# A change to a kernel

A Trainium2 kernel in raw Bass. Each change is traced through the code before it is run; then its result is given, and at the end why.

## The inputs

From the reference program:

~~~python
D_MODEL = 1024
BATCH = 1
SEQ = 512
DEPTH = 4
DEC_BATCH = 1
DEC_SEQ = 32
PAST_LEN = 256
CHUNK = 64
EPS = 1e-6
NEG_INF = -1e30
MIXER_PATTERN = ('gla', 'band_attn', 'rglru')
GLA_HEADS = 4
GLA_DK = D_MODEL // 2 // GLA_HEADS
GLA_DV = D_MODEL // GLA_HEADS
GLA_GATE_RANK = 16
GLA_GATE_TAU = 16.0
GLA_IN = 2 * GLA_HEADS * GLA_DK + 2 * GLA_HEADS * GLA_DV
ATT_HEADS = 16
ATT_DH = D_MODEL // ATT_HEADS
ATT_PREV_CHUNKS = 8
ATT_BAND = ATT_PREV_CHUNKS * CHUNK
ATT_MAX_REL = 128
LRU_WIDTH = ((4 * D_MODEL // 3 + 255) // 256) * 256
LRU_BLOCKS = 16
LRU_BLOCK = LRU_WIDTH // LRU_BLOCKS
CONV_WIDTH = 4
LRU_C = 8.0
D_FF = ((8 * D_MODEL // 3 + 255) // 256) * 256
kernel_name = 'hybrid_streaming_encoder_step'
~~~

The reference program's inputs, by name, type and shape:

~~~text
x_prompt: float32 [1, 512, 1024]
x_sample: float32 [1, 32, 1024]
state_l0_gla: float32 [1, 4, 128, 256]
cache_l1_k: float32 [1, 256, 16, 64]
cache_l1_v: float32 [1, 256, 16, 64]
state_l2_h: float32 [1, 1536]
state_l2_conv: float32 [1, 3, 1536]
state_l3_gla: float32 [1, 4, 128, 256]
l0_norm_mix: float32 [1024]
l0_gla_w_in: float32 [1024, 3072]
l0_gla_w_gate_a: float32 [1024, 16]
l0_gla_w_gate_b: float32 [16, 512]
l0_gla_b_gate: float32 [512]
l0_gla_head_norm: float32 [256]
l0_gla_w_out: float32 [1024, 1024]
l0_norm_ffn: float32 [1024]
l0_ffn_w_in: float32 [1024, 5632]
l0_ffn_w_out: float32 [2816, 1024]
l1_norm_mix: float32 [1024]
l1_att_w_qkv: float32 [1024, 3072]
l1_att_rel_bias: float32 [16, 257]
l1_att_w_out: float32 [1024, 1024]
l1_norm_ffn: float32 [1024]
l1_ffn_w_in: float32 [1024, 5632]
l1_ffn_w_out: float32 [2816, 1024]
l2_norm_mix: float32 [1024]
l2_lru_w_in: float32 [1024, 3072]
l2_lru_conv_w: float32 [4, 1536]
l2_lru_conv_b: float32 [1536]
l2_lru_w_rgate: float32 [16, 96, 96]
l2_lru_b_rgate: float32 [1536]
l2_lru_w_igate: float32 [16, 96, 96]
l2_lru_b_igate: float32 [1536]
l2_lru_lambda: float32 [1536]
l2_lru_w_out: float32 [1536, 1024]
l2_norm_ffn: float32 [1024]
l2_ffn_w_in: float32 [1024, 5632]
l2_ffn_w_out: float32 [2816, 1024]
l3_norm_mix: float32 [1024]
l3_gla_w_in: float32 [1024, 3072]
l3_gla_w_gate_a: float32 [1024, 16]
l3_gla_w_gate_b: float32 [16, 512]
l3_gla_b_gate: float32 [512]
l3_gla_head_norm: float32 [256]
l3_gla_w_out: float32 [1024, 1024]
l3_norm_ffn: float32 [1024]
l3_ffn_w_in: float32 [1024, 5632]
l3_ffn_w_out: float32 [2816, 1024]
final_norm: float32 [1024]
~~~

## The kernel

This version passes the check below. Parts that the changes do not touch are left out, as marked.

~~~python
from contextlib import ExitStack
import concourse.bass as bass
from concourse import mybir
F32 = mybir.dt.float32
F32R = mybir.dt.float32r
U32 = mybir.dt.uint32
ALU = mybir.AluOpType
ACT = mybir.ActivationFunctionType
AX = mybir.AxisListType
ds = bass.ds
P = 128
D_MODEL, SEQ, DEC_SEQ, PAST = 1024, 512, 32, 256
TOK = SEQ + DEC_SEQ
HALF = TOK // 2
XT = D_MODEL // P
# ... lines 16 to 21 stand in the diff
VT = GLA_DV // P
ATT_HEADS, ATT_DH, MAX_REL = 16, 64, 128
PAIRS = ATT_HEADS // 2
# ... lines 25 to 28 left out
ALL, SAMPLE = slice(0, P), slice(P - DEC_SEQ, P)
PAIR_STEPS = 3 * XT
WARM_UP = 23
SUM_AT, SPREAD_AT = 6, 2
# ... lines 33 to 58 left out
KMAX = 12
VEC_A = [("l0_norm_mix", XT), ("l0_norm_ffn", XT), ("l1_norm_mix", XT), ("l1_norm_ffn", XT),
# ... lines 61 to 63 left out
VEC_B = [("l2_lru_conv_b", LT), ("l2_lru_b_rgate", LT), ("l2_lru_b_igate", LT), ("l2_lru_lambda", LT),
         ("state_l2_h", LT), ("l2_lru_conv_w", CONV_W * LT)]
VEC_C = [("state_l2_conv", CPAD * LT)]
def columns(vectors):
    at, out = 0, {}
# ... lines 69 to 72 left out
COL_A, ROWS_A = columns(VEC_A)
COL_B, ROWS_B = columns(VEC_B)
COL_C, ROWS_C = columns(VEC_C)
# ... lines 76 to 79 left out
    at, base = 0, {}
# ... lines 81 to 86 left out
def encoder_step(nc, d, o, layers=4):
    base, total_blocks = schedule(layers)
    stat_of, n_stat = {}, 0
# ... lines 90 to 98 left out
    with ctx:
        def sb(name, shape, dt=F32, c=ctx):
            return c.enter_context(nc.sbuf_tensor(name, shape, dt))
        def sem(name):
            return ctx.enter_context(nc.semaphore(name))
        x = sb("x", [P, XT, TOK])
        xg_hi = sb("xg_hi", [P, XT, TOK], F32R)
        xg_lo = sb("xg_lo", [P, XT, TOK], F32R)
        raw = [sb(f"raw{s}", [P, KMAX, P]) for s in range(2)]
        w_hi = [sb(f"w_hi{s}", [P, KMAX, P], F32R) for s in range(2)]
        w_lo = [sb(f"w_lo{s}", [P, KMAX, P], F32R) for s in range(2)]
        ident = sb("ident", [P, P])
        mean_x = sb("mean_x", [P, 1])
        mean_h = sb("mean_h", [P, P])
        eps = sb("eps", [P, 1])
        vec_a = sb("vec_a", [P, ROWS_A])
        vec_b = sb("vec_b", [P, ROWS_B])
        vec_c = sb("vec_c", [P, ROWS_C])
# ... lines 117 to 121 left out
        rstd = sb("rstd", [P, TOK])
# ... lines 123 to 131 left out
        def make_start(a):
            return dict(x_rows=a("x_rows", [P, QT + 1, D_MODEL]), vec_rows=a("vec_rows", [P, 3, P]),
# ... lines 134 to 137 left out
            return dict(h_hi=a("h_hi", [P, FH, TOK], F32R), h_lo=a("h_lo", [P, FH, TOK], F32R),
                        g=a("ffn_g", [P, TOK]), sg=a("ffn_sg", [P, TOK]), u=a("ffn_u", [P, TOK]))
        def make_gla(a):
# ... lines 141 to 151 stand in the diff
                     y_hi=a("gla_y_hi", [P, XT, TOK], F32R))
            with ExitStack() as c:
                b["on"] = sb("gla_on", [P, XT, TOK], F32, c)
            b["y_lo"] = a("gla_y_lo", [P, XT, TOK], F32R)
            return b
        def make_att(a):
            b = {n: [a(f"att_{n}{c}", [P, TOK]) for c in range(2)] for n in ("q", "k", "v")}
            b.update(y_hi=a("att_y_hi", [P, XT, TOK], F32R), y_lo=a("att_y_lo", [P, XT, TOK], F32R),
# ... lines 160 to 181 left out
        ST, FF, GL, AT, LR, EN = (with_region(m) for m in
                                  (make_start, make_ffn, make_gla, make_att, make_lru, make_end))
        slot = [ctx.enter_context(nc.psum_tensor(f"slot{s}", [P, 2, 512], F32)) for s in range(2)]
        aux = [ctx.enter_context(nc.psum_tensor(f"aux{i}", [P, 2, 512], F32)) for i in range(2)]
        A0, A1, A2, A3 = (aux[i // 2][:, i % 2, :] for i in range(4))
        def halves(ap):
            return ap.rearrange("p (a n) -> p a n", a=2)
        def one(t, m, cols=slice(0, TOK), rows=slice(0, P)):
            return t[rows, ds(m, 1), cols].rearrange("p a n -> p (a n)")
# ... lines 191 to 197 stand in the diff
        s_hi, s_lo, s_mm, s_free = sem("w_hi"), sem("w_lo"), sem("block_done"), sem("block_read")
        s_xt, s_x0, s_xhi, s_xlo = sem("x_turned"), sem("x_start"), sem("xg_hi"), sem("xg_lo")
        s_xsq, s_xad, s_sq = sem("x_square"), sem("square_added"), sem("squares_summed")
        s_st1, s_rms, s_inv, s_st2, s_rstd = (sem(n) for n in ("mean_mm", "rms", "inv_rms", "inv_spread", "inv_ready"))
        s_sg, s_h, s_hhi, s_hlo = sem("ffn_silu"), sem("ffn_h"), sem("h_hi"), sem("h_lo")
        s_wb, s_gm, s_z, s_abs, s_exp, s_ln, s_mn, s_g, s_b, s_e, s_df, s_ekd = (sem("gla_" + n) for n in (
            "gate_b_in", "gate_mm", "z", "abs", "exp", "ln", "min", "g", "cumsum", "exps", "diff", "exp_kd"))
        s_qe, s_ke, s_kd, s_vtm, s_vte, s_kdm, s_kde, s_atm, s_ate, s_um, s_s, s_om, s_oe, s_sil = (sem("gla_" + n) for n in (
# ... lines 206 to 211 stand in the diff
        s_kc = [sem(f"att_cache_in{c}") for c in range(2)]
        s_btm, s_tm, s_te, s_kvo, s_sm, s_sc, s_p, s_iv, s_pn, s_ptm, s_pte, s_pvm, s_ahi, s_alo = (
            sem("att_" + n) for n in ("bias_masked", "turned", "turned_read", "kv_out", "score_mm",
                                      "score", "prob", "inv_sum", "prob_normed", "prob_turned", "prob_read",
                                      "pv_mm", "y_hi", "y_lo"))
        s_last, s_lastx = sem("att_last_pair_mm"), sem("att_last_pair_added")
        s_pad, s_gw0, s_gin, s_gelu, s_cst, s_c0, s_tap, s_tail, s_gmm, s_gsg, s_th, s_ta, s_w, s_sqr, s_ix, s_u, s_scan, s_htail = (
            sem("lru_" + n) for n in ("pad", "gate_zero", "gate_in", "gelu", "conv_state", "conv0", "taps", "x_tail",
                                      "gate_mm", "sigmoid", "tanh", "exps", "w", "sqrt", "ix", "u", "scan", "h_tail"))
        s_lyv, s_lyhi, s_lylo, s_tlm, s_tlr, s_tlo, s_le, s_l = (sem("lru_" + n) for n in (
            "y", "y_hi", "y_lo", "tail_turned", "tail_rows", "tail_out", "lam_exp", "lam"))
        s_xf, s_ym, s_ye, s_yd, s_ya, s_yo, s_lab = (sem(n) for n in (
            "end_x_gain", "end_turned", "end_rows", "end_scaled_dve", "end_scaled_act", "y_out", "lam_abs"))
        s_go, s_lst, s_p0, s_tri, s_hp = (sem(n) for n in ("go_ones", "lam_steps", "pool_consts", "tri", "head_square"))
# ... lines 226 to 255 left out
        def norm_no(i, name):
            if name == "mix_out":
                return stat_of[i, "ffn"]
            return stat_of[i + 1, "mix"] if i < last else stat_of["final"]
        def next_k(i, name):
            n = ORDER.index(name) + 1
# ... lines 262 to 264 left out
                return None
            return "low" if MIXERS[i + 1] == "gla" else XT
# ... lines 267 to 273 stand in the diff
            sp.dma_start(ST["x_rows"][SAMPLE, QT, :], d["x_sample"][0]).then_inc(s_xr[QT], 16)
            for t in range(QT):
                sp.dma_start(ST["x_rows"][:, t, :], d["x_prompt"][0, t * P:(t + 1) * P, :]).then_inc(s_xr[t], 16)
            def load_vectors():
                for v, vectors in enumerate((VEC_A, VEC_B, VEC_C)):
                    at = 0
                    for name, rows in vectors:
                        src = d[name]
                        form = {1: "(c p) -> c p", 2: "b (c p) -> (b c) p", 3: "a b (c p) -> (a b c) p"}[len(src.shape)]
                        sp.dma_start(ST["vec_rows"][at:at + rows, v, :], src.rearrange(form, p=P)).then_inc(s_vec, 16)
                        at += rows
            def load(b, par, src, kt):
                if not (isinstance(b, int) and b < 2):
                    sp.wait_ge(s_lo, b - 1)
                sp.dma_start(raw[par][:, 0:kt, :], src).then_inc(s_raw[par], 16)
# ... lines 289 to 303 left out
            for i in range(layers):
                pre, kind = f"l{i}_", MIXERS[i]
                b0 = base[i, "mix_in"]
                if kind == "gla":
                    gl = gla_no[i]
                    w, p0 = w3(pre + "gla_w_in"), b0 % 2
                    if b0:
                        sp.wait_ge(s_lo, b0 - 1)
# ... lines 312 to 317 left out
                    def store_states(h):
                        sp.wait_ge(s_s, (h + (4 * gl + 1)) * (NCHUNK + 1))
                        for n, src in zip((2, 3) if gl == 0 else (12, 13), (GL["s"][:, NCHUNK - 1, :], GL["s_out"][:, :])):
                            sp.dma_start(o[n][0, h, :, :], src).then_inc(s_sout, 16)
# ... lines 322 to 337 left out
                elif kind == "att":
# ... lines 339 to 348 left out
                    def store_kv(j):
                        sp.wait_ge(s_te, 3 * j + 3)
                        for n, src in ((4, AT["k_t"]), (5, AT["v_t"])):
                            dst = o[n].rearrange("a (t p) h e -> (a p) t (h e)", p=P)
                            sp.dma_start(dst[:, :, j * P:(j + 1) * P], src[:, 0:QT, :]).then_inc(s_kvo, 16)
                            dst = o[n + 2].rearrange("a t h e -> (a t) (h e)")
# ... lines 355 to 395 left out
                if kind == "lru":
                    sp.wait_ge(s_tlr, 1)
                    for n, r0, r1 in ((9, 0, 3), (11, 3, 6), (8, 6, 7), (10, 7, 8)):
                        dst = (o[n][0] if r1 <= 6 else o[n]).rearrange("c (n p) -> (c n) p", p=P)
                        sp.dma_start(dst, LR["tail_rows"][r0 * LT:r1 * LT, :]).then_inc(s_tlo, 16)
# ... lines 401 to 421 left out
        def _(act):
            act.dma_start(ST["gain_rows"][P - DEC_SEQ:P - DEC_SEQ + XT, :], d["l0_norm_mix"].rearrange("(c p) -> c p", p=P)).then_inc(s_g0, 16)
            act.dma_start(raw[0][:, 0, :].rearrange("p (k n) -> p k n", k=XT), w3("l0_gla_w_gate_a")).then_inc(s_raw[0], 16)
            def split(b, par, kt):
                if kt is None:
                    return
                act.wait_ge(s_raw[par], (b - par) * 8 + 16)
# ... lines 429 to 436 stand in the diff
                act.activation(one(xg_hi, m), one(x, m), ACT.Copy, scale=gain(norm, m)).then_inc(s_xhi, 1)
            def x_square(k, m, par, first=False):
# ... lines 439 to 449 left out
                act.activation(sq_x[par][:, :], one(x, m), ACT.Square).then_inc(s_xsq, 1)
            def stat(k):
                act.wait_ge(s_st1, k)
                act.activation(rms5[:, :], A2[:, 480:481 + QT], ACT.Sqrt, bias=eps[:, 0:1]).then_inc(s_rms, 1)
            act.wait_ge(s_cd, 1)
            for n, t in enumerate((QT, *range(QT))):
                rows = SAMPLE if t == QT else ALL
                act.wait_ge(s_xr[t], 16)
# ... lines 458 to 463 stand in the diff
                act.activation(x[:, m, 0:SEQ], X_BANKS[m], ACT.Copy).then_inc(s_x0a, 1)
            def x_part(m):
                if m in X_BY_ACT:
                    act.wait_ge(s_x0a, X_BY_ACT.index(m) + 1)
                else:
                    act.wait_ge(s_x0, len([n for n in range(m) if n not in X_BY_ACT]) + 1)
# ... lines 470 to 472 left out
            x_copy(3)
            x_part(2)
# ... lines 475 to 489 stand in the diff
                act.activation(lam_t[0][:, :], lam_t[0][:, :], ACT.Exp, scale=-1.0).then_inc(s_le, 1)
            def gla(i, b0):
# ... lines 492 to 515 left out
                def kd_rows(h):
# ... lines 517 to 519 left out
                    act.activation(GL["kd_t"][:, 0:QT, :], A3[:, :].rearrange("p (t n) -> p t n", n=P),
                                   ACT.Copy).then_inc(s_kde, 1)
# ... lines 522 to 549 left out
                def silu(m):
                    act.wait_ge(s_free, b0 + R0 + m + 1)
                    act.activation(GL["r"][:, m % 2, :], GL["r"][:, m % 2, :], ACT.Silu).then_inc(s_sil, 1)
                def y_split(m):
                    act.wait_ge(s_yv, gl * XT + m + 1)
                    act.activation(GL["y_hi"][:, m, :], GL["yv"][:, :], ACT.Copy).then_inc(s_yhi, 1)
                def head_step(h, n):
# ... lines 557 to 562 left out
                    if n in (38, 40):
                        v_rows(h, (38, 40).index(n))
                    if n in (58, 62):
                        o_read(h, (58, 62).index(n))
                    if n == 67:
                        head_rms(h)
                if b0:
# ... lines 570 to 575 stand in the diff
                        split(b0 + b + 1, (b0 + b + 1) % 2, XT)
                    if k == 2 and b > R0:
                        silu(b - 1 - R0)
# ... lines 579 to 584 left out
            def attention(i, b0):
# ... lines 586 to 594 left out
                def rows_out(j, n):
# ... lines 596 to 599 left out
                    if n < 2:
                        dst = AT["k_t"] if n == 0 else AT["v_t"]
# ... lines 602 to 676 left out
            def lru(i, b0):
# ... lines 678 to 689 left out
                def sigmoid(g, m):
                    t, dst = m // 2, (LR["r"], LR["i"])[m % 2]
# ... lines 692 to 796 left out
            for i in range(layers):
# ... lines 798 to 800 left out
                for hf in range(2):
                    b0, q0 = base[i, f"up{hf}"], (2 * i + hf) * FH
                    def up(t, first, nxt):
# ... lines 804 to 806 left out
                        act.wait_ge(s_free, b0 + t * 2 + 1)
# ... lines 808 to 810 left out
                        act.activation(one(FF["h_hi"], t), FF["u"][:, :], ACT.Copy).then_inc(s_hhi, 1)
# ... lines 812 to 821 left out
            act.wait_ge(s_inv, stat_of["final"] + 1)
            act.wait_ge(s_ye, XT)
            for h, cols in enumerate(END_HALVES):
                act.activation(EN["rows"][:, 3, cols], EN["rows"][:, 3, cols], ACT.Copy, scale=inv5[:, 3:4]).then_inc(s_ya, 1)
# ... lines 826 to 828 left out
        def _(dve):
            dve.memset(w_lo[0][:, 0, :].bitcast(F32), 0.0)
            dve.memset(w_lo[1][:, 0:4, :].bitcast(F32), 0.0).then_inc(s_wz, 1)
            dve.memset(mean_x[:, :], 1.0 / D_MODEL)
# ... lines 833 to 838 left out
            def split(b, par, kt):
                if kt is None:
# ... lines 841 to 849 stand in the diff
            def last_square(k):
                dve.wait_ge(s_xsq, XT * k)
                dve.wait_ge(s_xad, (XT - 2) * k)
                dve.tensor_tensor(sq_sum[:, :], sq_sum[:, :], sq_x[(XT - 1) % 2][:, :], ALU.add).then_inc(s_sq, 1)
            def xg_split(m, norm, u):
                dve.wait_ge(s_xhi, u + 1)
                dve.scalar_tensor_tensor(one(xg_lo, m), one(x, m), gain(norm, m), one(xg_hi, m).bitcast(F32),
                                         ALU.mult, ALU.subtract).then_inc(s_xlo, 1)
            def read(b, par, dst, rows=P):
                dve.wait_ge(s_mm, b + 1)
# ... lines 860 to 867 stand in the diff
                dve.wait_ge(s_rstd, k + 1)
            dve.wait_ge(s_xt, 1)
            dve.tensor_copy(x[:, :, SEQ:TOK], A3[:, 0:XT * DEC_SEQ].rearrange("p (m n) -> p m n", n=DEC_SEQ)).then_inc(s_xs, 1)
            dve.tensor_copy(vec_a[:, 0:XT], A3[:, XT * DEC_SEQ:XT * DEC_SEQ + XT]).then_inc(s_vc, 1)
            def x_copy(m):
                dve.wait_ge(s_xt, m + 2)
                dve.tensor_copy(x[:, m, 0:SEQ], X_BANKS[m]).then_inc(s_x0, 1)
            def x_rest(m):
                xg_split(m, "l0_norm_mix", m)
            x_copy(0)
            x_copy(1)
            split(0, 0, "low")
            x_rest(0)
            x_copy(2)
# ... lines 882 to 898 stand in the diff
                done = 0
                def step(ins):
# ... lines 901 to 924 left out
                dve.tensor_tensor(lru_c8[:, :], low[:, :], tmp[:, :], ALU.add).then_inc(s_l, 1)
                dve.wait_ge(s_l, 1)
                dve.tensor_scalar(lru_c16[:, :], lru_c8[:, :], 2.0, None, ALU.mult).then_inc(s_l, 1)
            def gla(i, b0):
                gl = gla_no[i]
                bg, hn = COL_A[f"l{i}_gla_b_gate"], COL_A[f"l{i}_gla_head_norm"]
                def take(n):
                    b = b0 + n
                    if n < R0:
# ... lines 934 to 941 left out
                        dst = (GL["q"][:, :], GL["k"][:, :], GL["v"][:, 0, :], GL["v"][:, 1, :])[j]
                    else:
                        dst = GL["r"][:, (n - R0) % 2, :]
# ... lines 945 to 988 left out
                def state(h, c):
# ... lines 990 to 992 left out
                    if c == NCHUNK:
                        dve.wait_ge(s_sin, q * 16 + 16)
                        dve.wait_ge(s_sout, q * 32)
# ... lines 996 to 1010 left out
                    dve.scalar_tensor_tensor(GL["on"][:, 2 * h + j, :], GL["o"][:, j, :], vec_a[:, hn + j:hn + j + 1],
                                             GL["inv"][:, :], ALU.mult, ALU.mult).then_inc(s_on, 1)
# ... lines 1013 to 1016 left out
                def y_rest(m):
                    dve.wait_ge(s_yhi, gl * XT + m + 1)
                    dve.tensor_tensor(GL["y_lo"][:, m, :], GL["yv"][:, :], GL["y_hi"][:, m, :].bitcast(F32),
                                      ALU.subtract).then_inc(s_ylo, 1)
                def head_step(h, n):
# ... lines 1022 to 1036 left out
                    if n == 69:
                        head_inv(h)
                    if n in (70, 71):
# ... lines 1040 to 1051 stand in the diff
                        take(b - 1)
                    if k == 2:
                        split(b0 + b + 1, (b0 + b + 1) % 2, XT)
# ... lines 1055 to 1063 left out
            def attention(i, b0):
                def take(n):
                    b, (j, part) = b0 + n, (n // 3, n % 3)
                    dst = AT[("q", "k", "v")[part]][j % 2]
# ... lines 1068 to 1072 left out
                    else:
                        dve.wait_ge(s_mm, b + 1)
                        dve.scalar_tensor_tensor(halves(dst[:, ::-1]), slot[b % 2][:, :, 0:HALF], -ATT_DH ** -0.5,
                                                 halves(rstd[:, :]), ALU.mult, ALU.mult).then_inc(s_free, 1)
# ... lines 1077 to 1287 left out
            for i in range(layers):
# ... lines 1289 to 1291 left out
                for hf in range(2):
                    b0, q0 = base[i, f"up{hf}"], (2 * i + hf) * FH
                    def up(t, first, nxt):
# ... lines 1295 to 1305 left out
                        dve.tensor_tensor(one(FF["h_lo"], t), FF["u"][:, :], one(FF["h_hi"], t).bitcast(F32),
                                          ALU.subtract).then_inc(s_hlo, 1)
# ... lines 1308 to 1315 left out
            dve.wait_ge(s_rms, stat_of["final"] + 1)
            dve.reciprocal(inv5[:, :], rms5[:, :]).then_inc(s_inv, 1)
            dve.wait_ge(s_inv, stat_of["final"] + 1)
# ... lines 1319 to 1321 left out
                    dve.tensor_scalar(EN["rows"][:, t, cols], EN["rows"][:, t, cols], inv5[:, t:t + 1], None,
                                      ALU.mult).then_inc(s_yd, 1)
        @block.tensor
        def _(pe):
            def turn(out, in_, at=0):
                rows = slice(at, at + in_.shape[0])
                return pe.transpose(out, in_, ident[rows, rows])
            pe.wait_ge(s_wz, 1)
# ... lines 1330 to 1338 left out
            turn(A3[:, XT * DEC_SEQ:XT * DEC_SEQ + XT], ST["gain_rows"][P - DEC_SEQ:P - DEC_SEQ + XT, :], P - DEC_SEQ)
            pe.wait_ge(s_xr[QT], 16)
            for m in range(XT):
                ins = turn(A3[:, m * DEC_SEQ:(m + 1) * DEC_SEQ], ST["x_rows"][SAMPLE, QT, m * P:(m + 1) * P], P - DEC_SEQ)
            ins.then_inc(s_xt, 1)
            for t in range(QT):
                pe.wait_ge(s_xr[t], 16)
                for m in range(XT):
                    if t == 0 and m == XT - 1:
                        pe.wait_ge(s_vc, 1)
                    ins = turn(X_BANKS[m][:, t * P:(t + 1) * P], ST["x_rows"][:, t, m * P:(m + 1) * P])
# ... lines 1350 to 1360 stand in the diff
                        ins = pe.matmul(slot[par][:, hf, 0:HALF], w[par][:, k, :], a[:, k, hf * HALF:(hf + 1) * HALF],
                                        start=(k == 0 and at == 0), stop=(k == kt - 1 and at == 2))
                return ins
# ... lines 1364 to 1370 stand in the diff
            def mm_block(b, par, kt, hi, lo, ready=None, hooks={}, between=None, low=False):
                pe.wait_ge(s_lo, b + 1)
                if not (isinstance(b, int) and b < 2):
                    pe.wait_ge(s_free, b - 1)
                for k in range(kt):
                    if k in hooks:
                        hooks[k]()
                    if ready:
                        pe.wait_ge(ready[0], ready[1](k))
                    ins = low_step(par, k) if low else k_step(par, k, kt, hi, lo)
                    if k == kt - 1:
                        ins.then_inc(s_mm, 1)
                    if between:
                        between(k)
            def stat_sum(k, mean):
                pe.wait_ge(s_sq, k)
                for t in range(QT + 1):
                    cols = slice(t * P, (t + 1) * P) if t < QT else slice(TOK - P, TOK)
                    ins = pe.matmul(A2[:, 480 + t:481 + t], sq_sum[:, cols], mean[:, 0:1], start=True, stop=True)
# ... lines 1390 to 1416 stand in the diff
                    wb = GL["wb"][:, h * P:(h + 1) * P]
                    pe.matmul(A2[:, 0:HALF], wb, GL["low"][:, 0:HALF], start=True, stop=True)
                    pe.matmul(A3[:, 0:HALF], wb, GL["low"][:, HALF:TOK], start=True, stop=True).then_inc(s_gm, 1)
                def turn_kd(h):
# ... lines 1421 to 1423 left out
                    for t in range(QT):
                        ins = turn(A3[:, t * P:(t + 1) * P], GL["kd"][:, t * P:(t + 1) * P])
# ... lines 1426 to 1439 left out
                def turn_v(h, j):
                    q = h + 4 * gl
                    pe.wait_ge(s_free, b0 + 4 * h + 4 + j)
                    pe.wait_ge(s_hrt, q)
                    for t in range(QT):
                        ins = turn((A0, A1)[j][:, t * P:(t + 1) * P], GL["v"][:, j, t * P:(t + 1) * P])
                    if j:
                        pe.wait_ge(s_kde, q + 1)
                        turn(A3[0:DEC_SEQ, 0:P], GL["v"][:, 0, SEQ:TOK])
                        turn(A3[0:DEC_SEQ, P:2 * P], GL["v"][:, 1, SEQ:TOK])
                        ins = turn(A3[0:DEC_SEQ, 2 * P:3 * P], GL["kd"][:, SEQ:TOK])
                    ins.then_inc(s_vtm, 1)
                def outer(h, c):
                    q = h + 4 * gl
                    rows = slice(c % 2 * CHUNK, c % 2 * CHUNK + (CHUNK if c < NCHUNK else DEC_SEQ))
                    if c == NCHUNK:
                        pe.wait_ge(s_vte, 2 * q + 2)
                    if c == 1:
                        pe.wait_ge(s_ate, 2 * q + 2)
                        if h < GLA_HEADS - 1:
                            pe.wait_ge(s_z, q + 2)
                    if 3 <= c < NCHUNK:
                        pe.wait_ge(s_s, q * (NCHUNK + 1) + (c - 2 if c < 7 else 7))
                    pe.matmul(OUTER_BANK[c][:, 0:GLA_DV], GL["kd_t"][rows, c // 2, :], GL["v_t"][rows, c // 2, :],
                              start=True, stop=True).then_inc(s_um, 1)
                def out(h, j, t):
                    q, bank, vj = h + 4 * gl, (A0, A1)[j], slice(j * P, (j + 1) * P)
                    qe = GL["qe"][h % 2]
                    if j == 0:
                        pe.wait_ge(s_s, q * (NCHUNK + 1) + max(5, 2 * t + 2))
                    elif t == 0:
                        pe.wait_ge(s_s, (q + 1) * (NCHUNK + 1))
                        for n in range(VT):
                            cols, vn = slice(n * DEC_SEQ, (n + 1) * DEC_SEQ), slice(n * P, (n + 1) * P)
                            pe.matmul(A2[:, cols], GL["v_t"][0:DEC_SEQ, QT, vn], GL["at_s"][:, :], start=True, stop=False)
                            pe.matmul(A2[:, cols], s_in[:, vn], qe[:, SEQ:TOK], start=False, stop=True)
                    ins = pe.matmul(bank[:, t * P:(t + 1) * P], GL["v_t"][:, t, vj], GL["at"][:, t, :], start=True, stop=False)
                    for c in (2 * t, 2 * t + 1):
                        if c:
                            cols = slice(c * CHUNK, (c + 1) * CHUNK)
                            ins = pe.matmul(bank[:, cols], GL["s"][:, c - 1, vj], qe[:, cols], start=False, stop=bool(c % 2))
                    if t == QT - 1:
                        ins.then_inc(s_om, 1)
                def mean_sq(h):
                    pe.wait_ge(s_hp, h + 4 * gl + 1)
                    pe.matmul(A0[:, :], mean_h[:, :], GL["sq0"][:, 0:SEQ], start=True, stop=True)
                    pe.matmul(A1[:, 0:DEC_SEQ], mean_h[:, :], GL["sq0"][:, SEQ:TOK], start=True, stop=True).then_inc(s_hst, 1)
# ... lines 1487 to 1512 stand in the diff
                            head_step(h, n)
                    return step
                for b in range(2, GLA_BLOCKS):
                    mm_block(b0 + b, (b0 + b) % 2, XT, xg_hi, xg_lo, between=steps(b))
                return GL["y_hi"], GL["y_lo"], (s_ylo, lambda n: gl * XT + n + 1)
            def attention(i, b0):
                def scores(j, t):
                    z, (q, k) = j * ITEMS + t, (AT["q"][j % 2], AT["k"][j % 2])
                    if t == 0:
                        pe.wait_ge(s_free, b0 + 3 * j + 3)
# ... lines 1523 to 1714 left out
        def _(pool):
            pool.memset(ident[:, :], 0.0).then_inc(s_p0, 1)
            pool.memset(ST["tri_f"][:, :], 1.0).then_inc(s_p0, 1)
            pool.memset(ST["bias_rows"][:, :], -1.0).then_inc(s_p0, 1)
# ... lines 1719 to 1721 left out
            pool.affine_select(ST["tri_f"][:, :], ST["tri_f"][:, :], pattern=[[1, P]], compare_op=ALU.is_ge, fill=0.0, base=0,
                               channel_multiplier=-1).then_inc(s_p0, 1)
            pool.wait_ge(s_p0, 4)
            pool.memset(ST["tri_f"][0:CHUNK, CHUNK:P], 0.0).then_inc(s_p0, 1)
            pool.wait_ge(s_p0, 5)
            pool.tensor_copy(tri[:, :], ST["tri_f"][:, :]).then_inc(s_tri, 1)
            flat = SEQ - 1 - MAX_REL
            pool.dma_start(ST["rel_rev"][:, :], d["rel_rev"][:, 0:REL - 1]).then_inc(s_rel, 16)
            pool.wait_ge(s_rel, 16)
            pool.tensor_scalar(ST["bias_rows"][:, 0:flat], ST["bias_rows"][:, 0:flat], ST["rel_rev"][:, 0:1], None, ALU.mult)
            pool.tensor_scalar(ST["bias_rows"][:, flat:flat + REL - 1], ST["rel_rev"][:, :], -1.0, None,
# ... lines 1733 to 1738 stand in the diff
                    pool.wait_ge(s_xsq, m + (XT * (k - 1) + 1))
                    if m > 1:
                        pool.wait_ge(s_xad, m + ((XT - 2) * (k - 1) - 1))
                    pool.tensor_tensor(sq_sum[:, :], sq_sum[:, :], sq_x[par][:, :], ALU.add).then_inc(s_xad, 1)
# ... lines 1743 to 1745 left out
                            pool.wait_ge(ready, count)
                    add(m, m % 2)
# ... lines 1748 to 1755 stand in the diff
                    pool.wait_ge(s_e, q + 1)
                    pool.wait_ge(s_atm, q)
# ... lines 1758 to 1762 left out
                def squares(h):
                    q = h + 4 * gl
                    pool.wait_ge(s_oe, 2 * q + 2)
                    pool.tensor_tensor(GL["sq0"][:, :], GL["sq0"][:, :], GL["sq1"][:, :], ALU.add).then_inc(s_hp, 1)
                for h in range(GLA_HEADS):
                    keys(h)
# ... lines 1769 to 1775 stand in the diff
                    pool.wait_ge(s_bt[j % 2], (j // 2 + 1) * 16)
                    pool.memset(AT["bias"][j % 2][CHUNK:P, :, SEQ - CHUNK:SEQ], -NEG_INF).then_inc(s_btm, 1)
                return ((s_kvo, 64 * PAIRS),)
            def lru(i, b0):
                conv_state = vec_c[:, :].rearrange("p (r c) -> p r c", c=LT)
                pool.wait_ge(s_mm, b0 + 1)
                pool.memset(LR["gate_w"][:, :, :, :], 0.0).then_inc(s_gw0, 1)
                def state_in(n):
# ... lines 1784 to 1786 left out
                    pool.tensor_copy(LR["xp"][n % 2][:, CS:CS + CPAD].unsqueeze(2), conv_state[:, :, n:n + 1]).then_inc(s_cst, 1)
                def tail_x(n):
                    xp = LR["xp"][n % 2]
                    pool.wait_ge(s_free, b0 + lru_x(n) + 1)
# ... lines 1791 to 1841 left out
~~~

## The check

Each version is built for the chip and then run in the instruction-level simulator with its race detector on. The run must end, and the outputs must be finite and agree with the reference within bounds. A version can fail by a data race, a semaphore race, a deadlock, NaN or inf, wrong values, a read of memory that it has not written, or a refusal by the build. The simulator fills memory that was never written with NaN and refuses most reads of bytes that still belong to an earlier tile.

## Change 1, to the kernel above

~~~diff
--- before.py
+++ after.py
@@ -16,6 +16,7 @@
 EPS = 1e-6
 NEG_INF = -1e30
 GLA_HEADS, GLA_DK, GLA_DV, GATE_RANK, GATE_TAU = 4, 128, 256, 16, 16.0
+GATE_ROWS = 6 * GATE_RANK
 CHUNK = 64
 NCHUNK = SEQ // CHUNK
 QT = SEQ // P
@@ -141,11 +142,12 @@
             b = {n: a("gla_" + n, [P, TOK]) for n in
                  ("q", "k", "z", "mn", "ez", "b", "eb", "enb", "ekd", "ke", "kd", "inv", "sq0", "sq1")}
             b["yv"] = b["q"]
+            b["wb_in"], b["low_in"] = b["sq0"][0:GATE_ROWS, 0:GLA_HEADS * GLA_DK], b["sq1"][0:GATE_ROWS, :]
             b["qe"] = [a(f"gla_qe{c}", [P, TOK]) for c in range(2)]
             b["dec"] = [a(f"gla_dec{c}", [P, NCHUNK + 1]) for c in range(2)]
             for n in ("v", "r", "o"):
                 b[n] = a("gla_" + n, [P, VT, TOK])
-            b.update(low=a("gla_low", [2 * GATE_RANK, TOK]), wb=a("gla_wb", [2 * GATE_RANK, GLA_HEADS * GLA_DK]),
+            b.update(low=a("gla_low", [GATE_ROWS, TOK], F32R), wb=a("gla_wb", [GATE_ROWS, GLA_HEADS * GLA_DK], F32R),
                      v_t=a("gla_v_t", [P, QT + 1, GLA_DV]), kd_t=a("gla_kd_t", [P, QT + 1, P]),
                      at=a("gla_at", [P, QT, P]), at_s=a("gla_at_s", [DEC_SEQ, DEC_SEQ]),
                      s=a("gla_s", [P, NCHUNK, GLA_DV]), s_out=a("gla_s_out", [P, GLA_DV]),
@@ -191,7 +193,7 @@
         bias_dram = nc.dram_tensor("bias_scratch", (ATT_HEADS, BT_ROW), F32).ap()
         s_vec, s_rel, s_bs = sem("vec_rows_in"), sem("rel_in"), sem("bias_stored")
         s_xr, s_g0 = [sem(f"x_rows_in{t}") for t in range(QT + 1)], sem("first_gain_in")
-        s_wz, s_xs, s_x0a, s_rsq = sem("warm_zero"), sem("x_sample"), sem("x_start_act"), sem("row_squares")
+        s_wlo1, s_wz, s_xs, s_x0a, s_rsq = sem("w_lo_first"), sem("warm_zero"), sem("x_sample"), sem("x_start_act"), sem("row_squares")
         s_cd, s_cp, s_row = sem("const_vector"), sem("const_pool"), sem("bias_rows")
         s_vt, s_vc = sem("vectors_turned"), sem("vectors_ready")
         s_raw = [sem(f"raw_in{s}") for s in range(2)]
@@ -206,6 +208,7 @@
             "qe", "ke", "kd", "v_turned", "v_rows", "kd_turned", "kd_rows", "scores", "masked", "outer", "state",
             "o_mm", "o_read", "silu"))
         s_asm = sem("gla_sample_scores")
+        s_wbh, s_wbl, s_lwh, s_lwl = (sem("gla_" + n) for n in ("gate_b_hi", "gate_b_lo", "low_hi", "low_lo"))
         s_at0, s_sin, s_sout, s_hst, s_hrt, s_hn, s_on, s_yv, s_yhi, s_ylo = (sem("gla_" + n) for n in (
             "at_zero", "state_in", "state_out", "head_mean", "head_rms", "head_inv", "o_normed", "y", "y_hi", "y_lo"))
         s_bt = [sem(f"att_bias_in{c}") for c in range(2)]
@@ -267,7 +270,13 @@
         def split_tiles(i, name):
             return XT * (1 + 2 * i + (name == "down1"))
         X_BANKS = [slot[m // 2][:, m % 2, :] for m in range(4)] + [A0, A1, A2, A3]
-        X_BY_ACT = (3, 5, 7)
+        X_BY_ACT = (3, 5, 6, 7)
+        def low_part(par, n):
+            at = w_hi[par][:, 0:XT, 0:GATE_ROWS].rearrange("p k (c n) -> p k c n", n=2 * GATE_RANK)
+            return at[:, :, :, n * GATE_RANK:(n + 1) * GATE_RANK]
+        def low_raw(par):
+            at = raw[par][:, 0, :].rearrange("p (k n) -> p k n", k=XT).unsqueeze(2)
+            return at.broadcast_to([P, XT, 3, GATE_RANK])
         block = ctx.enter_context(nc.Block())
         @block.sync
         def _(sp):
@@ -429,8 +438,7 @@
                 if not (isinstance(b, int) and b < 2):
                     act.wait_ge(s_mm, b - 1)
                 if kt == "low":
-                    act.activation(w_hi[par][:, 0:XT, 0:GATE_RANK], raw[par][:, 0, :].rearrange("p (k n) -> p k n", k=XT),
-                                   ACT.Copy).then_inc(s_hi, 1)
+                    act.activation(low_part(par, 0), low_raw(par), ACT.Copy).then_inc(s_hi, 1)
                 else:
                     act.activation(w_hi[par][:, 0:kt, :], raw[par][:, 0:kt, :], ACT.Copy).then_inc(s_hi, 1)
             def xg_split(m, norm):
@@ -458,6 +466,7 @@
                 act.activation(ST["squares"][rows, t, :], ST["x_rows"][rows, t, :], ACT.Square,
                                accum_out=row_sq[rows, t:t + 1]).then_inc(s_rsq, 1)
             split(0, 0, "low")
+            split(1, 1, XT)
             act.wait_ge(s_vc, 1)
             def x_copy(m):
                 act.wait_ge(s_xt, m + 2)
@@ -475,15 +484,15 @@
             x_part(3)
             x_copy(5)
             x_part(4)
-            split(1, 1, XT)
+            x_copy(6)
             x_part(5)
             x_copy(7)
             x_part(6)
             x_part(7)
             act.wait_ge(s_rsq, QT + 1)
             act.activation(rms5[:, :], row_sq[:, :], ACT.Sqrt, bias=eps[:, 0:1], scale=1.0 / D_MODEL).then_inc(s_rms, 1)
-            act.wait_ge(s_vc, 4)
             def decay_abs():
+                act.wait_ge(s_vc, 4)
                 lam = vec_b[:, COL_B["l2_lru_lambda"]:COL_B["l2_lru_lambda"] + LT]
                 act.activation(lam_t[0][:, :], lam, ACT.Abs).then_inc(s_lab, 1)
                 act.wait_ge(s_lab, 1)
@@ -570,6 +579,10 @@
                     split(b0 + 1, (b0 + 1) % 2, XT)
                     stat(stat_of[i, "mix"])
                 split(b0 + 2, b0 % 2, XT)
+                act.wait_ge(s_wb, 96 * (gl + 1))
+                act.activation(GL["wb"][:, :], GL["wb_in"], ACT.Copy).then_inc(s_wbh, 1)
+                act.wait_ge(s_free, b0 + 1)
+                act.activation(GL["low"][:, :], GL["low_in"], ACT.Copy).then_inc(s_lwh, 1)
                 for n in range(XT, XT * (GLA_BLOCKS - 1)):
                     b, k = n // XT + 1, n % XT
                     if k == 1:
@@ -841,9 +854,8 @@
                     return
                 dve.wait_ge(s_hi, b + 1)
                 if kt == "low":
-                    dve.tensor_tensor(w_hi[par][:, 0:XT, GATE_RANK:2 * GATE_RANK],
-                                      raw[par][:, 0, :].rearrange("p (k n) -> p k n", k=XT),
-                                      w_hi[par][:, 0:XT, 0:GATE_RANK].bitcast(F32), ALU.subtract).then_inc(s_lo, 1)
+                    dve.tensor_tensor(low_part(par, 1), low_raw(par), low_part(par, 0).bitcast(F32),
+                                      ALU.subtract).then_inc(s_lo, 1)
                 else:
                     dve.tensor_tensor(w_lo[par][:, 0:kt, :], raw[par][:, 0:kt, :], w_hi[par][:, 0:kt, :].bitcast(F32),
                                       ALU.subtract).then_inc(s_lo, 1)
@@ -860,8 +872,12 @@
                 dve.tensor_tensor(halves(dst), slot[par][0:rows, :, 0:HALF], halves(rstd[0:rows, :]),
                                   ALU.mult).then_inc(s_free, 1)
             def stat(k, dst):
+                stat_inv(k)
+                stat_take(k, dst)
+            def stat_inv(k):
                 dve.wait_ge(s_rms, k + 1)
                 dve.reciprocal(inv5[:, :], rms5[:, :]).then_inc(s_inv, 1)
+            def stat_take(k, dst):
                 dve.wait_ge(s_st2, k + 1)
                 dve.tensor_copy(dst[:, 0:SEQ], A3[:, :])
                 dve.tensor_copy(dst[:, SEQ:TOK], A2[:, 0:DEC_SEQ]).then_inc(s_rstd, 1)
@@ -882,17 +898,13 @@
             x_rest(1)
             x_rest(2)
             x_copy(4)
-            x_rest(3)
-            x_rest(4)
-            x_copy(6)
-            split(1, 1, XT)
-            x_rest(5)
-            x_rest(6)
-            x_rest(7)
-            dve.wait_ge(s_vt, 3)
-            dve.tensor_copy(vec_a[:, XT:ROWS_A], A3[:, XT:ROWS_A]).then_inc(s_vc, 1)
-            for v, (dst, rows) in enumerate(((vec_b, ROWS_B), (vec_c, ROWS_C)), 1):
-                dve.tensor_copy(dst[:, :], A3[:, v * P:v * P + rows]).then_inc(s_vc, 1)
+            for m in range(3, XT):
+                x_rest(m)
+            def take_vectors():
+                dve.wait_ge(s_vt, 3)
+                dve.tensor_copy(vec_a[:, XT:ROWS_A], A0[:, XT:ROWS_A]).then_inc(s_vc, 1)
+                for v, (dst, rows) in enumerate(((vec_b, ROWS_B), (vec_c, ROWS_C)), 1):
+                    dve.tensor_copy(dst[:, :], A0[:, v * P:v * P + rows]).then_inc(s_vc, 1)
             def decays_of_lru():
                 e, z, z2, poly, tmp, low = lam_t
                 lam = vec_b[:, COL_B["l2_lru_lambda"]:COL_B["l2_lru_lambda"] + LT]
@@ -1040,12 +1052,28 @@
                         o_norm(h, n - 70)
                 if b0:
                     split(b0 + 1, (b0 + 1) % 2, XT)
-                stat(stat_of[i, "mix"], rstd)
+                    stat(stat_of[i, "mix"], rstd)
+                    read(b0, b0 % 2, GL["low_in"], GATE_ROWS)
+                    split(b0 + 2, b0 % 2, XT)
+                else:
+                    stat_inv(0)
+                    dve.wait_ge(s_hi, 3)
+                    dve.wait_ge(s_wlo1, 1)
+                    dve.tensor_tensor(w_lo[0][:, 0:XT, :], raw[0][:, 0:XT, :], w_hi[0][:, 0:XT, :].bitcast(F32),
+                                      ALU.subtract).then_inc(s_lo, 2)
+                    stat_take(0, rstd)
+                    read(0, 0, GL["low_in"], GATE_ROWS)
+                    take_vectors()
+                mid, end = slice(2 * GATE_RANK, 4 * GATE_RANK), slice(4 * GATE_RANK, GATE_ROWS)
+                dve.wait_ge(s_wbh, gl + 1)
+                dve.tensor_tensor(GL["wb"][end, :], GL["wb_in"][end, :], GL["wb"][end, :].bitcast(F32),
+                                  ALU.subtract).then_inc(s_wbl, 1)
+                dve.wait_ge(s_lwh, gl + 1)
+                dve.tensor_tensor(GL["low"][mid, :], GL["low_in"][mid, :], GL["low"][mid, :].bitcast(F32),
+                                  ALU.subtract).then_inc(s_lwl, 1)
                 dve.wait_ge(s_bs, 16)
                 dve.memset(GL["at"][:, :, :], 0.0)
                 dve.memset(GL["at_s"][:, :], 0.0).then_inc(s_at0, 1)
-                read(b0, b0 % 2, GL["low"][:, :], 2 * GATE_RANK)
-                split(b0 + 2, b0 % 2, XT)
                 for n in range(XT, XT * (GLA_BLOCKS - 1)):
                     b, k = n // XT + 1, n % XT
                     if k == 0:
@@ -1350,11 +1378,9 @@
                     if t == QT - 1:
                         ins.then_inc(s_xt, 1)
             def turn_vectors():
-                pe.wait_ge(s_x0a, 3)
                 pe.wait_ge(s_vec, 16 * (len(VEC_A) + len(VEC_B) + len(VEC_C)))
                 for v, rows in enumerate((ROWS_A, ROWS_B, ROWS_C)):
-                    turn(A3[:, v * P:v * P + rows], ST["vec_rows"][0:rows, v, :]).then_inc(s_vt, 1)
-            pe.wait_ge(s_x0, 2)
+                    turn(A0[:, v * P:v * P + rows], ST["vec_rows"][0:rows, v, :]).then_inc(s_vt, 1)
             def k_step(par, k, kt, hi, lo):
                 for w, a, at in ((w_hi, hi, 0), (w_hi, lo, 1), (w_lo, hi, 2)):
                     for hf in range(2):
@@ -1364,7 +1390,7 @@
             def low_step(par, k):
                 for a in (xg_hi, xg_lo):
                     for hf in range(2):
-                        ins = pe.matmul(slot[par][0:2 * GATE_RANK, hf, 0:HALF], w_hi[par][:, k, 0:2 * GATE_RANK],
+                        ins = pe.matmul(slot[par][0:GATE_ROWS, hf, 0:HALF], w_hi[par][:, k, 0:GATE_ROWS],
                                         a[:, k, hf * HALF:(hf + 1) * HALF], start=(k == 0 and a is xg_hi),
                                         stop=(k == XT - 1 and a is xg_lo))
                 return ins
@@ -1390,27 +1416,41 @@
                 ins.then_inc(s_st1, 1)
             def stat_spread(k):
                 pe.wait_ge(s_inv, k + 1)
-                if k == 0:
-                    pe.wait_ge(s_vc, 4)
                 for t in range(QT):
                     turn(A3[:, t * P:(t + 1) * P], inv5[:, t:t + 1].broadcast_to([P, P]))
                 turn(A2[:, 0:DEC_SEQ], inv5[SAMPLE, QT:QT + 1].broadcast_to([DEC_SEQ, P]), P - DEC_SEQ).then_inc(s_st2, 1)
             def first_two(i, b0, k, seen, low=False):
                 p0 = b0 % 2
-                hooks = {SUM_AT: lambda: stat_sum(k, mean_x)} if k else {}
+                hooks = {SUM_AT: lambda: stat_sum(k, mean_x)}
                 mm_block(b0, p0, XT, xg_hi, xg_lo, ready=(s_xlo, lambda n: seen + n + 1), hooks=hooks, low=low)
-                if k == 0:
-                    turn_vectors()
-                    pe.wait_ge(s_x0, 3)
                 mm_block(b0 + 1, 1 - p0, XT, xg_hi, xg_lo, hooks={SPREAD_AT: lambda: stat_spread(k)})
+            def first_pair(b0):
+                pe.wait_ge(s_lo, 1)
+                pe.wait_ge(s_x0, 2)
+                for k in range(XT):
+                    pe.wait_ge(s_xlo, k + 1)
+                    ins = low_step(b0 % 2, k)
+                    if k == XT - 1:
+                        ins.then_inc(s_mm, 1)
+                        pe.wait_ge(s_x0a, len(X_BY_ACT))
+                        stat_spread(0)
+                    if k == 0:
+                        pe.wait_ge(s_wlo1, 1)
+                        pe.wait_ge(s_x0, 3)
+                        pe.wait_ge(s_x0a, 1)
+                    if k < XT - 1:
+                        k_step((b0 + 1) % 2, k, XT, xg_hi, xg_lo)
+                k_step((b0 + 1) % 2, XT - 1, XT, xg_hi, xg_lo).then_inc(s_mm, 1)
+                turn_vectors()
             def gla(i, b0):
                 gl = gla_no[i]
                 def gate(h):
                     q = h + 4 * gl
                     if h == 0:
-                        pe.wait_ge(s_wb, 32 * (gl + 1))
-                        pe.wait_ge(s_free, b0 + 1)
-                        pe.wait_ge(s_rstd, stat_of[i, "mix"] + 1)
+                        if i == 0:
+                            pe.wait_ge(s_vc, 4)
+                        pe.wait_ge(s_wbl, gl + 1)
+                        pe.wait_ge(s_lwl, gl + 1)
                     else:
                         pe.wait_ge(s_ate, 2 * q)
                         pe.wait_ge(s_vte, 2 * q)
@@ -1487,26 +1527,30 @@
                 def head_step(h, n):
                     if n == 9:
                         gate(h)
-                    if n == 33:
+                    if n == 34:
                         turn_kd(h)
-                    if n == 34:
                         scores(h)
-                    if n == 36:
+                    if n == 37:
                         scores_sample(h)
-                    if n in (37, 39):
-                        turn_v(h, (37, 39).index(n))
-                    if n == 45:
+                        turn_v(h, 0)
+                    if n == 39:
+                        turn_v(h, 1)
+                    if n == 46:
                         outer(h, NCHUNK)
-                    if n in (46, 48, 50):
-                        outer(h, n - 46)
-                        outer(h, n - 45)
-                    if n in (52, 53):
-                        outer(h, n - 46)
-                    if 54 <= n < 54 + VT * QT:
-                        out(h, (n - 54) // QT, (n - 54) % QT)
+                    if n in (46, 48, 50, 53):
+                        c = 2 * (46, 48, 50, 53).index(n)
+                        outer(h, c)
+                        outer(h, c + 1)
+                    if n in (55, 57, 59, 61):
+                        m = 2 * (55, 57, 59, 61).index(n)
+                        for at in (m, m + 1):
+                            out(h, at // QT, at % QT)
                     if n == 66:
                         mean_sq(h)
-                first_two(i, b0, stat_of[i, "mix"], XT * 2 * i, low=True)
+                if i == 0:
+                    first_pair(b0)
+                else:
+                    first_two(i, b0, stat_of[i, "mix"], XT * 2 * i, low=True)
                 def steps(b):
                     def step(k):
                         for h, n in heads_at((b - 1) * XT + k):
@@ -1733,6 +1777,10 @@
                                ALU.mult).then_inc(s_row, 1)
             pool.wait_ge(s_row, 1)
             pool.dma_start(bias_dram, ST["bias_rows"][:, :]).then_inc(s_bs, 16)
+            pool.wait_ge(s_hi, 2)
+            pool.wait_ge(s_xt, 1)
+            pool.tensor_tensor(w_lo[1][:, 0:XT, :], raw[1][:, 0:XT, :], w_hi[1][:, 0:XT, :].bitcast(F32),
+                               ALU.subtract).then_inc(s_wlo1, 1)
             pool.wait_ge(s_bs, 16)
             def x_norm_sum(k, stored=()):
                 def add(m, par):
@@ -1748,8 +1796,8 @@
             def gla(i, b0):
                 gl = gla_no[i]
                 pool.wait_ge(s_mm, b0 + 1)
-                for n in range(2):
-                    pool.dma_start(GL["wb"][n * GATE_RANK:(n + 1) * GATE_RANK, :], d[f"l{i}_gla_w_gate_b"]).then_inc(s_wb, 16)
+                for n in range(6):
+                    pool.dma_start(GL["wb_in"][n * GATE_RANK:(n + 1) * GATE_RANK, :], d[f"l{i}_gla_w_gate_b"]).then_inc(s_wb, 16)
                 def keys(h):
                     q = h + 4 * gl
                     pool.wait_ge(s_free, b0 + 4 * h + 3)
@@ -1769,7 +1817,7 @@
                     if h:
                         squares(h - 1)
                 squares(GLA_HEADS - 1)
-                return ((s_wb, 32 * (gl + 1)), (s_sout, 32 * GLA_HEADS * (gl + 1)))
+                return ((s_wb, 96 * (gl + 1)), (s_sout, 32 * GLA_HEADS * (gl + 1)))
             def attention(i, b0):
                 pool.wait_ge(s_sq, stat_of[i, "mix"])
                 for j in range(PAIRS):
~~~

### Trace

1. The hunks in order.
   - `GATE_ROWS` = 96.
   - `wb_in`/`low_in` alias rows 0:96 of `sq0`/`sq1`; `low` and `wb` become 96-row F32R.
   - New semaphores `s_wlo1, s_wbh, s_wbl, s_lwh, s_lwl`.
   - `X_BY_ACT` gains 6; helpers `low_part`, `low_raw`.
   - ACT: low split in three copies, `split(1)` earlier, `x_copy(6)`, `s_vc` wait moved into `decay_abs`, rounding copies of `wb` and `low`.
   - DVE: low split, `stat` cut in two, vectors from A0, layer 0 writes `w_lo[0]` with `s_lo` +2, residuals of `wb` and `low`.
   - PE: vectors into A0, 96-row low step, `first_pair`, new gate waits, shifted head steps.
   - Pool: `w_lo[1]` residual, six DMAs for `wb_in`.

2. Shapes. `low_part(par, n)` is [128, 8, 3, 16] in columns 32c+16n. `low_raw` is [128, 8, 16] with a step-0 middle dim of 3, also [128, 8, 3, 16]. Each has three free dims. The low block yields rows 32c+0..15 from the high weights and 32c+16..31 from the residual weights, so rows 0:32, 32:64 and 64:96 are identical. Slot output is 96 partitions by 272 fp32, 1088 bytes, inside a bank.

3. Gate arithmetic. `low` holds high, residual (`mid` = 32:64), high. `wb` holds high, high, residual (`end` = 64:96). The contraction gives hi·hi + lo·hi + hi·lo. Six DMAs of 16 rows fill all 96 rows of `wb_in`. Only lo·lo is lost. The in-place subtractions start at partitions 32 and 64, with both SBUF inputs in one quadrant. No partition grows: the columns stay 544 and 512.

4. Start banks. DVE copies m = 0, 1, 2, 4 (`s_x0` 1..4); ACT copies 3, 5, 6, 7 (`s_x0a` 1..4). `x_part(4)` waits `s_x0` for 3+1 = 4. `low_step` into slot[0] waits `s_x0` 2. `k_step` into slot[1] waits `s_x0` 3 and `s_x0a` 1, the copies of banks 2 and 3. `stat_spread(0)` into A2/A3 waits `s_x0a` 4. The early vector read of A3 precedes the m = 7 turn through `pe.wait_ge(s_vc, 1)`.

5. A0 has no direct wait in `turn_vectors`; can it overwrite x tile 4? Before it, PE waits `s_xlo` 8. `x_rest(4)` waits `s_xhi` 5, which ACT gives after `s_x0` 4. That chain orders the copy out of A0. DVE reads A0 after `s_vt` 3. `gate(0)` waits `s_vc` 4, and `turn_v` comes much later.

6. Can Pool overwrite the warm-up zeros in `w_lo[1]`? PE waits `s_wz` before warming up and increments `s_xt` afterwards; the Trainium skill's TensorE page says matmuls complete in program order. Pool waits `s_xt` 1, so both the memset and those reads are over. `s_hi` 2 orders the rounded weights. `first_pair` waits `s_wlo1` before its first `k_step`.

7. `s_lo` runs 1 (low split), then 3 (the +2), then 4 for block 3. SP's load 2 waits 1. Load 3 waits 2, met only at 3, after DVE waited `s_wlo1`; Pool's read of raw[1] is therefore finished. Block 2 waits 3. An increment of 2 on a compute instruction is unusual: the Trainium skill's overview lists compute increments as 1. No refusal follows from the printed lines, so this stays a risk.

8. Layer 0 cycle check. DVE `stat_inv(0)` needs `s_rms` 1, given by ACT after all x parts. DVE then needs `s_hi` 3. ACT `split(2)` needs `s_mm` 1, which comes from `low_step` 7, and raw[0] at 32, loaded after `s_lo` 1. PE then passes `stat_spread(0)` on `s_inv` 1. `stat_take` gets `s_st2`, and `read(0)` gives `s_free` 1. ACT's wait on `s_wb` 96 needs Pool, which needs `s_mm` 1 and `s_bs`, after its waits `s_hi` 2 and `s_xt` 1. ACT copies `low`, and DVE waits `s_wbh`, `s_lwh`. No cycle appears.

9. Could `decay_abs` deadlock, its `s_vc` 4 needing `s_hi` 3? Only if called before ACT's `split(2)`. The call is not printed; it cannot carry the verdict.

10. The gate lost its waits on `s_free` and `s_rstd`. `s_lwl` follows `s_lwh`, which follows `s_free` b0+1, which follows the `s_rstd` wait inside `stat_take`. A2/A3 have thus been read before the gate writes them. For gl = 1, counts are 192 for `s_wb` and 2 for the others.

11. Reuse of `sq0`/`sq1`. The first head's squares depend on the gate, which waits both residuals. Those follow the ACT copies and the DVE reads of the inputs, so neither buffer is overwritten early. `low` and `wb` themselves stay separate for the later heads.

12. Overlay with the start buffers. `wb_in` DMAs follow Pool's `s_bs` 16. DVE's write of `low_in` now precedes its `s_bs` wait. Does `sq1` share bytes with `bias_rows`, still being read by the bias DMA? `sq1` is the fourteenth 2176-byte buffer, about 28288..30464 from the region start if packed from there. The place of `bias_rows` and the allocator are left out. `squares` and `x_rows` are finished through the ACT and PE chain to `s_mm` 1. The overlap cannot be established.

13. Head steps. `turn_kd` 33→34, `scores_sample` 36→37, outer(8) 45→46, outer 6 52→53, outputs in pairs at 55, 57, 59, 61. Outers: n=46 gives 0,1; 48 gives 2,3; 50 gives 4,5; 53 gives 6,7. Outputs 0..3 finish at 57 before `o_read` at 58; 4..7 finish at 61 before 62. Order within a head is unchanged, and no shift crosses a block of eight steps. If heads start 32 steps apart, `turn_kd(h+1)` now meets `mean_sq(h)` at 66; banks are A3 against A0/A1. `mean_sq` needs Pool's `squares(h)`, after `keys(h+1)`, whose visible waits do not need that turn.

14. The Pool subtraction touches only SBUF, legal for GpSimd. `decay_abs` was the only printed early ACT reader of the late vectors. Later ACT work follows the gate's `s_vc` 4.

15. Weighing: no certain fault was found. The riskiest access is Pool's write of `w_lo[1]`, closed by `pool.wait_ge(s_xt, 1)` and `pe.wait_ge(s_wlo1, 1)`. Remaining doubt lies in the hidden overlay of `bias_rows`, the call of `decay_abs`, and the +2 increment. The forecast is that the version passes.

Verdict before the run: it passes the check (chance of passing: 76 in 100).

### Result

The version passed the check.

## Why change 1 passed

A near version failed with a semaphore race:

~~~text
SemaphoreRace: SP (I-80) waits for semaphore $121 w_lo >= 1, which can be met by Pool (I-19159) (incremented it to 1) and also by DVE (I-3947) (incremented it to 2): on hardware the wait may pass after either.
~~~

From that version to this one:

~~~diff
--- before.py
+++ after.py
@@ -194,5 +194,5 @@
         s_vec, s_rel, s_bs = sem("vec_rows_in"), sem("rel_in"), sem("bias_stored")
         s_xr, s_g0 = [sem(f"x_rows_in{t}") for t in range(QT + 1)], sem("first_gain_in")
-        s_wz, s_xs, s_x0a, s_rsq = sem("warm_zero"), sem("x_sample"), sem("x_start_act"), sem("row_squares")
+        s_wlo1, s_wz, s_xs, s_x0a, s_rsq = sem("w_lo_first"), sem("warm_zero"), sem("x_sample"), sem("x_start_act"), sem("row_squares")
         s_cd, s_cp, s_row = sem("const_vector"), sem("const_pool"), sem("bias_rows")
         s_vt, s_vc = sem("vectors_turned"), sem("vectors_ready")
@@ -1058,5 +1058,8 @@
                 else:
                     stat_inv(0)
-                    split(2, 0, XT)
+                    dve.wait_ge(s_hi, 3)
+                    dve.wait_ge(s_wlo1, 1)
+                    dve.tensor_tensor(w_lo[0][:, 0:XT, :], raw[0][:, 0:XT, :], w_hi[0][:, 0:XT, :].bitcast(F32),
+                                      ALU.subtract).then_inc(s_lo, 2)
                     stat_take(0, rstd)
                     read(0, 0, GL["low_in"], GATE_ROWS)
@@ -1433,5 +1436,5 @@
                         stat_spread(0)
                     if k == 0:
-                        pe.wait_ge(s_lo, 2)
+                        pe.wait_ge(s_wlo1, 1)
                         pe.wait_ge(s_x0, 3)
                         pe.wait_ge(s_x0a, 1)
@@ -1778,5 +1781,5 @@
             pool.wait_ge(s_xt, 1)
             pool.tensor_tensor(w_lo[1][:, 0:XT, :], raw[1][:, 0:XT, :], w_hi[1][:, 0:XT, :].bitcast(F32),
-                               ALU.subtract).then_inc(s_lo, 1)
+                               ALU.subtract).then_inc(s_wlo1, 1)
             pool.wait_ge(s_bs, 16)
             def x_norm_sum(k, stored=()):
~~~

The easiest place to break is the counting of `s_lo`. Two engines now make the first full residuals: Pool writes `w_lo[1]` and DVE writes `w_lo[0]`. SP's load of block 2 into `raw[0]` waits for `s_lo` 1, meant as DVE's low split having read `raw[0]`.

In the near version Pool's subtraction ended in `.then_inc(s_lo, 1)`. Its waits, `s_hi` 2 and `s_xt` 1, do not order it with DVE's low split. The message shows the wait of SP `w_lo >= 1` being met by Pool (I-19159) or by DVE (I-3947). Pool increments `s_lo` once, so DVE's increment to 2 is its first, the low split. Passing on Pool's increment would let the load overwrite `raw[0]` under DVE's read. PE's `pe.wait_ge(s_lo, 1)` has the same ambiguity.

Here Pool signals `s_wlo1`, and PE waits `pe.wait_ge(s_wlo1, 1)` before its first `k_step`. DVE waits `dve.wait_ge(s_wlo1, 1)` and then adds 2. `s_lo` goes 1, 3, 4, all from DVE, so 1 means the low split, and the load of block 3, waiting for 2, passes only at 3, after Pool has read `raw[1]`.

The rule, that a wait must not be satisfiable by an increment that it does not count and that is ordered neither after the wait nor after the increments it counts, fits the message; the values come from the code.

The trace in hindsight. The forecast was right. Step 7 decided it: it recounts as 1, then 3, then 4, with loads waiting 1 and 2 and block 2 waiting 3. It did not say that Pool's own increment of `s_lo` is the danger avoided, and step 15 chose the warm-up overwrite of `w_lo[1]` as the riskiest place instead.



The run settles for build and simulator the +2 increment (step 7), the `decay_abs` call (step 9) and the `bias_rows` overlap (step 12); a run on the chip is not run. Step 6 rested on left-out warm-up lines, step 9 on an unprinted call, step 12 on an unprinted layout, and step 13 on an assumed head spacing.

To carry over. When part of a counted sequence moves to another engine, list every wait on that semaphore and ask whether the new engine's increment could meet it before the old one. If so, look for a separate semaphore that the original engine waits on before it adds the combined count.
